# A change to a kernel

A Trainium2 kernel in raw Bass. Each change is traced through the code before it is run; then its result is given, and at the end why.

## The inputs

From the reference program:

~~~python
D_MODEL = 1024
BATCH = 1
SEQ = 1024
DEPTH = 1
D_MIX = D_MODEL
RWKV_HEAD = 64
RWKV_HEADS = 8
RWKV_WIDTH = RWKV_HEADS * RWKV_HEAD
DECAY_LORA = 64
ICLR_LORA = 64
GATE_LORA = 128
MLA_HEADS = 8
MLA_NOPE = 64
MLA_ROPE = 32
MLA_V = 64
MLA_WIDTH = MLA_HEADS * MLA_V
Q_LORA = 384
KV_LORA = 256
ROPE_BASE = 10000.0
ATTN_BLOCK = 128
D_FF = 4 * D_MODEL
ALPHA = (2 * DEPTH) ** 0.25
BETA = (8 * DEPTH) ** -0.25
LN_EPS = 1e-5
RMS_EPS = 1e-6
GN_EPS = 64e-5
RWKV_SPLITS = [RWKV_WIDTH, RWKV_WIDTH, RWKV_WIDTH, DECAY_LORA, ICLR_LORA, GATE_LORA]
MLA_SPLITS = [Q_LORA, KV_LORA, MLA_ROPE]
RWKV_COLS = sum(RWKV_SPLITS)
MLA_COLS = sum(MLA_SPLITS)
IN_COLS = RWKV_COLS + MLA_COLS
kernel_name = "hymba_rwkv7_mla_deepnorm_layer"
_drawn_inputs = setup_inputs
def setup_inputs(seed: int = 0) -> dict:
    key = jax.random.key(seed)
    ks = jax.random.split(key, 26)
    f32 = jnp.float32
    nrm = lambda k, shape, s: jax.random.normal(k, shape, f32) * s
    L = DEPTH
    x = jax.random.normal(ks[0], (BATCH, SEQ, D_MODEL), f32)
    offset = jax.random.randint(ks[1], (BATCH, 1), 0, 4096, dtype=jnp.int32)
    positions = (offset + jnp.arange(SEQ, dtype=jnp.int32)[None, :]).astype(jnp.int32)
    return {
        "x": x,
        "positions": positions,
        "w_in": nrm(ks[2], (L, D_MODEL, IN_COLS), D_MODEL ** -0.5),
        "shift_mu": jax.random.uniform(ks[3], (L, RWKV_COLS), f32),
        "decay_w0": jax.random.uniform(ks[4], (L, RWKV_WIDTH), f32, -5.0, 1.0),
        "decay_w2": nrm(ks[5], (L, DECAY_LORA, RWKV_WIDTH), 0.1),
        "iclr_a0": nrm(ks[6], (L, RWKV_WIDTH), 0.5),
        "iclr_a2": nrm(ks[7], (L, ICLR_LORA, RWKV_WIDTH), 0.1),
        "gate_g2": nrm(ks[8], (L, GATE_LORA, RWKV_WIDTH), GATE_LORA ** -0.5),
        "k_k": 0.85 + nrm(ks[9], (L, RWKV_WIDTH), 0.05),
        "k_a": 1.0 + nrm(ks[10], (L, RWKV_WIDTH), 0.05),
        "r_k": nrm(ks[11], (L, RWKV_HEADS, RWKV_HEAD), 0.1),
        "lnx_g": 1.0 + nrm(ks[12], (L, RWKV_WIDTH), 0.1),
        "lnx_b": nrm(ks[13], (L, RWKV_WIDTH), 0.01),
        "q_norm_g": 1.0 + nrm(ks[14], (L, Q_LORA), 0.1),
        "w_uq": nrm(ks[15], (L, Q_LORA, MLA_HEADS * (MLA_NOPE + MLA_ROPE)), Q_LORA ** -0.5),
        "kv_norm_g": 1.0 + nrm(ks[16], (L, KV_LORA), 0.1),
        "w_ukv": nrm(ks[17], (L, KV_LORA, MLA_HEADS * (MLA_NOPE + MLA_V)), KV_LORA ** -0.5),
        "w_out": nrm(ks[18], (L, D_MIX, D_MODEL), BETA * D_MIX ** -0.5),
        "ln1_g": 1.0 + nrm(ks[19], (L, D_MODEL), 0.1),
        "ln1_b": nrm(ks[20], (L, D_MODEL), 0.01),
        "w_ffn1": nrm(ks[21], (L, D_MODEL, D_FF), D_MODEL ** -0.5),
        "w_ffn2": nrm(ks[22], (L, D_FF, D_MODEL), BETA * D_FF ** -0.5),
        "ln2_g": 1.0 + nrm(ks[23], (L, D_MODEL), 0.1),
        "ln2_b": nrm(ks[24], (L, D_MODEL), 0.01),
    }
def setup_inputs(seed=0):
    import zlib
    import numpy as np
    out = dict(_drawn_inputs(seed))
    spreads = {}
    factors = {'decay_w2': 5.632,
     'k_k': 61.592,
     'k_a': 17.667,
     'lnx_g': 8.275,
     'lnx_b': 64.0,
     'q_norm_g': 8.0,
     'kv_norm_g': 7.917,
     'ln1_b': 5.671,
     'ln2_b': 5.711}
    for name, (base, spread) in spreads.items():
        noise = np.random.default_rng([zlib.crc32(name.encode()), seed]).standard_normal(out[name].shape)
        drawn = base * np.exp(spread * noise) if base else spread * noise
        out[name] = __import__('jax').numpy.asarray(drawn.astype(out[name].dtype))
    for name, factor in factors.items():
        out[name] = (out[name] * factor).astype(out[name].dtype)
    return out
~~~

## The kernel

This version passes the check below. Parts that the changes do not touch are left out, as marked.

~~~python
from contextlib import ExitStack
import numpy as np
import concourse.bass as bass
from concourse import mybir
ALU = mybir.AluOpType
ACT = mybir.ActivationFunctionType
F32 = mybir.dt.float32
F32R = mybir.dt.float32r
I32 = mybir.dt.int32
AX_X = mybir.AxisListType.X
P = 128
D = 1024
S = 1024
# ... lines 14 to 17 left out
HD = 64
ROPE = 32
RW = NH * HD
RT = RW // P
# ... lines 22 to 24 left out
T_R, T_K, T_V, T_WA, T_G, T_CQ, T_CKV, T_PE = 0, 4, 8, 12, 13, 14, 17, 19
# ... lines 26 to 28 left out
CH = 64
GROUP = 32
NC_ = S // CH
# ... lines 32 to 51 left out
class Steps:
    def __init__(self, sem):
        self.sem, self.base, self.n = sem, 0, 0
    def on(self, eng):
        self.eng, self.base, self.n = eng, self.base + self.n, 0
        return self
    def mark(self, ins):
        ins.then_inc(self.sem, 1)
        self.n += 1
        return self.n
# ... lines 62 to 65 left out
        self.base, self.n = self.start + trip * per, 0
    def leave(self, trips):
        assert self.n == self.per, f"the body marks {self.n} steps"
        self.base, self.n = self.start + trips * self.per, 0
# ... lines 70 to 72 left out
    def at(self, name, kb, shape, dtype=F32):
        return self.nc.alloc_sbuf_tensor_at(name, shape, dtype, offset=BASE + int(kb * KB))
def sems(nc, ctx, *names):
    return [ctx.enter_context(nc.semaphore(n)) for n in names]
# ... lines 77 to 87 left out
def clear_released(nc):
    numbers = sorted(nc.released_uncleared_semaphores)
    runs = [i for i in range(len(numbers)) if i == 0 or numbers[i] != numbers[i - 1] + 1] + [len(numbers)]
    with nc.Block() as block:
        @block.sync
        def _(sp):
            for a, b in zip(runs, runs[1:]):
                sp.sem_clear(range(numbers[a], numbers[b - 1] + 1))
def head_sums(nc, out, square, ones_block, group):
    rows = slice(GROUP * group, GROUP * (group + 1))
    return nc.tensor.matmul(out[rows, :], ones_block[:, 0:P:P // GROUP], square, start=True, stop=True)
def spread_rows(nc, out, head_rows, values, group):
    rows = slice(GROUP * group, GROUP * (group + 1))
# ... lines 101 to 115 left out
def input_projection(nc, mem, k, t, x, w_in, positions):
# ... lines 117 to 122 left out
    hT, cols, ident, ps = k.hT, k.cols, k.ident, k.ps
# ... lines 124 to 127 left out
    SECOND_BANK = (4, 5, 6, 7, 1, 3, 4, 5)
# ... lines 129 to 135 left out
    k.r_d, k.key_d, k.v_d, k.cum_d, k.kk_d, k.beta_d = (
        dram(n, [P, RT, S]) for n in ("r_d", "key_d", "v_d", "cum_d", "kk_d", "beta_d"))
# ... lines 138 to 151 left out
    beta = [mem.at(f"beta_tile{j}", kb, [P, NC_, CH]) for j, kb in enumerate((26, 82))]
    kk = mem.at("kk_tile", 30, [P, NC_, CH])
    rate = mem.at("rate", 34, [P, S])
    undecay = mem.at("undecay_tile", 34, [P, NC_, CH])
    cum = mem.at("cum_tile", 74, [P, NC_, CH])
# ... lines 157 to 162 left out
    LATENTS = ((T_CQ, QLT, C_QG, QL), (T_CKV, KVLT, C_KVG, KVL))
    Z, A_, W, X = 4, 6, 6, 4
    SUM_BANK = (0, 0, 2, 2)
    pe32, sw32, rot64 = slice(64, 96), slice(96, 128), slice(64, 128)
    own = (slice(0, 64), slice(64, P))
# ... lines 168 to 177 left out
    NORM_ROWS = (slice(0, 64), slice(64, P), slice(0, P))
# ... lines 179 to 182 left out
    with ExitStack() as ctx:
# ... lines 184 to 211 left out
        def _(sp):
# ... lines 213 to 299 left out
        def _(pe):
            mm = nc.tensor.matmul
# ... lines 302 to 427 left out
        def _(act):
            A = nc.scalar.activation
            for n in range(2 * KT):
                g, kt = divmod(n, KT)
                act.wait_ge(xT_ready, n + 1)
                bank = SECOND_BANK[kt] if g else kt
# ... lines 434 to 452 left out
            def key_root(n):
# ... lines 454 to 456 left out
                rows = NORM_ROWS[n]
# ... lines 458 to 497 left out
            for n, (tile0, tiles, _, _) in enumerate(LATENTS):
# ... lines 499 to 502 left out
                A(square[:, n:n + tiles, :], hT[:, tile0:tile0 + tiles, :], ACT.Square).then_inc(squared, 1)
# ... lines 504 to 509 left out
            A(hT[0:64, T_WA, :], hT[0:64, T_WA, :], ACT.Tanh).then_inc(tanh_done, 1)
# ... lines 511 to 543 left out
            for raw, hi, _ in (k.w_rot, k.w_key):
                A(hi[:], raw[:], ACT.Copy).then_inc(up_hi, 1)
            evict(TRIPS - 1, 1)
            act.wait_ge(val_in, 16 * KVLT)
            A(k.w_val[1][:], k.w_val[0][:], ACT.Copy).then_inc(val_hi, 1)
        @block.vector
        def _(dve):
# ... lines 551 to 559 left out
            def mix(j, n):
# ... lines 561 to 563 left out
                V.scalar_tensor_tensor(dst, flat(2 * j)[:, 0:S - 1], cols[:, C_MU + slab:C_MU + slab + 1], dst,
                                       ALU.mult, ALU.add).then_inc(h_mixed[j], 1)
# ... lines 566 to 590 left out
            def add_squares():
                for j in range(2):
                    dve.wait_ge(h_mixed[j], 3)
                for n, (_, tiles, _, _) in enumerate(LATENTS):
                    dve.wait_ge(squared, n + 1)
                    for c in range(1, tiles):
                        if c > 1:
                            step.wait()
                        ins = V.tensor_tensor(square[:, n, :], square[:, n, :], square[:, n + c, :], ALU.add)
# ... lines 600 to 602 left out
            def rotate_key():
# ... lines 604 to 609 left out
                V.tensor_tensor(key_rot[pe32, :], key_rot[pe32, :], turns[pe32, :], ALU.add).then_inc(rotated, 1)
# ... lines 611 to 613 left out
            def normalise(n):
                step.wait()
                tile0, tiles, gain, _ = LATENTS[n]
# ... lines 617 to 631 left out
            def decay_sum(c):
# ... lines 633 to 641 left out
                V.tensor_tensor_scan(all_of(cum), reset[:], all_of(logw), 0.0, ALU.mult, ALU.add).then_inc(cum_done, 1)
# ... lines 643 to 655 left out
            def decay_keys(c):
                dve.wait_ge(decayed, 2 * c + 1)
                dve.wait_ge(beta_done, c + 1)
                V.tensor_tensor(kk[:, :, 1:CH], kk[:, :, 1:CH], decay[:, :, 0:CH - 1], ALU.mult).then_inc(keys_decayed, 1)
# ... lines 660 to 676 left out
            for g in range(2):
                cut = slice(g * HALF, (g + 1) * HALF)
                for kt in range(KT):
                    bank = SECOND_BANK[kt] if g else kt
# ... lines 681 to 688 left out
            V.tensor_scalar(keep[:], cols[:, C_MU:C_MU + SLABS], -1.0, 1.0, ALU.mult, ALU.add).then_inc(keep_done, 1)
# ... lines 690 to 712 left out
        def _(pool):
            G = nc.gpsimd
            def blend(c):
                pool.wait_ge(key_rate, c + 1)
                pool.wait_ge(kk_done, c + 1)
                G.tensor_tensor(hT[:, T_K + c, :], hT[:, T_K + c, :], rate[:], ALU.mult).then_inc(blend_done, 1)
            def undecay_beta(c):
                pool.wait_ge(decayed, 2 * c + 2)
                pool.wait_ge(beta_done, c + 1)
                G.tensor_tensor(beta[c % 2][:], beta[c % 2][:], undecay[:], ALU.mult).then_inc(beta_ready, 1)
# ... lines 723 to 725 left out
def mla(nc, mem, k, t):
    input_projection(nc, mem, k, t, *k.layer_in)
    hT, ident, ones, ps = k.hT, k.ident, k.ones, k.ps
# ... lines 729 to 746 left out
    solved = [mem.at(f"solved{c}", kb, [P, SB, SB]) for c, kb in enumerate((18, 34))]
    outer = mem.at("outer", 30, [P, NB, 256])
    k.own_merge = mem.at("own_merge", 111, [P, 12, CH], I32)
# ... lines 750 to 760 stand in the diff
    cos4, sin4 = mem.at("cos4", 191, [P, S]), mem.at("sin4", 203, [P, S])
    rope_a, rope_b = mem.at("rope_a", 22, [P, S]), mem.at("rope_b", 30, [P, S])
# ... lines 763 to 765 left out
    k.att_q = [mem.at(n, kb, [P, HALF]) for n, kb in (("att_late", 203), ("att_early", 205))]
# ... lines 767 to 782 left out
    A = (0, 1)
# ... lines 784 to 818 left out
    STAGE = {name: (n % 2, n) for n, name in enumerate(STAGED)}
    def pieces(name):
        kind, i = name
        j, _ = STAGE[name]
        rows = ROPE if kind == "rope" else HD
# ... lines 824 to 845 left out
    with ExitStack() as ctx:
        solve_in, solve_done, x_out, small_in, first_in = sems(
# ... lines 848 to 853 left out
            nc, ctx, "b_late_made", "b_rot_out", "b_turn_in", "b_turned", "b_rot_sum", "b_staged_hi", "b_staged_lo",
            "b_values_taken", "b_late_hi", "b_late_lo", "b_last_hi")
# ... lines 856 to 862 stand in the diff
        pv_done = sems(nc, ctx, "b_pv_late", "b_pv_early")
        y_done = sems(nc, ctx, "b_y_late", "b_y_early")
# ... lines 865 to 868 left out
        def _(sp):
# ... lines 870 to 876 left out
            def stage_leaves(name, of, done):
                _, n = STAGE[name]
# ... lines 879 to 913 left out
            for h in range(NH - 1):
# ... lines 915 to 920 left out
                if h == 4:
# ... lines 922 to 924 left out
                    for dst, src in ((hT[:, T_K:T_K + RT, :], k.key_d), (hT[:, T_R:T_R + RT, :], k.r_d),
                                     (k.kk_all[:], k.kk_d)):
                        sp.dma_start(dst, src).then_inc(reloaded, 16)
                    for p in range(2):
                        own = slice(64 * p, 64 * p + 64)
                        sp.dma_start(k.own_merge[own, :, :], t["merge"][own, :, own]).then_inc(small_in, 16)
                        sp.dma_start(k.eye[own, :], t["ident"][own, own]).then_inc(small_in, 16)
                    sp.dma_start(k.mask[:], t["chunk_mask"]).then_inc(small_in, 16)
                if h == 5:
                    sp.wait_ge(solve_done, 1 + NB)
# ... lines 935 to 949 stand in the diff
                            sp.dma_start(dst[own, :, :], matrices(x)[:, 0, p].rearrange("c r j -> r c j"))\
                                .then_inc(first_in, 16)
                rows = slice(64 * (h % 2), 64 * (h % 2) + 64)
# ... lines 953 to 956 left out
                for c in range(2):
                    for dst, src in ((ym_hi, k.att_hi), (ym_lo, k.att_lo)):
                        for a in range(2):
                            part = src[64 * c:64 * c + 64, 2 * P * a:2 * P * (a + 1)].rearrange("p (t q) -> p t q", t=2)
                            sp.dma_start(k.quarters(dst, rows, h // 2, c)[:, a, :, :].bitcast(F32), part.bitcast(F32))\
                                .then_inc(y_moved, 16)
# ... lines 963 to 971 stand in the diff
            def left(name):
                kind, i = name
# ... lines 974 to 1022 left out
            def scores(h, i):
# ... lines 1024 to 1026 left out
                rows = slice(qt * P, (qt + 1) * P)
# ... lines 1028 to 1054 left out
            def pv(h, g, kts):
# ... lines 1056 to 1064 left out
                base = (4, 0)[g]
# ... lines 1066 to 1119 left out
        def _(act):
            A_ = nc.scalar.activation
# ... lines 1122 to 1128 left out
            def stage_product(name):
# ... lines 1130 to 1133 left out
                A_(stage_hi[j][:], flat(PAIRS[pair]), ACT.Copy).then_inc(staged_hi, 1)
            def stage_late(h, b):
# ... lines 1136 to 1139 left out
                A_(stage_hi[j][:, halves[b]], ps[:, BANK_Y + b, :], ACT.Copy).then_inc((late_hi, staged_hi)[b], 1)
            def stage_rope(i):
                j = stage_free(("rope", i))
                act.wait_ge(rot_sum, i + 1)
                A_(stage_hi[j][:], rope_a[:], ACT.Copy).then_inc(staged_hi, 1)
            def rotary_out(i):
# ... lines 1146 to 1151 left out
                A_(rot_raw[:], flat(PAIRS[pair]), ACT.Copy).then_inc(rot_out, 1)
# ... lines 1153 to 1178 left out
            def y_out(h, g):
# ... lines 1180 to 1184 left out
                A_(k.att_q[g][:], ps[:, BANK_Y + g, :], ACT.Copy).then_inc(y_read[g], 1)
            def sweep(h):
                for i in range(TT):
# ... lines 1188 to 1202 left out
                    if h == NH - 1 and i == 6:
                        act.wait_ge(cum_in, 16)
                        act.wait_ge(x_out, 32 * NB)
                        A_(k.first_decay[:], k.cum_all[:, :, 0:CH], ACT.Exp, scale=-EXP_M05)
                        A_(k.first_undecay[:], k.cum_all[:, :, 0:CH], ACT.Exp, scale=EXP_M05).then_inc(first_exps, 1)
# ... lines 1208 to 1210 left out
            A_(w_nope[1][:], w_nope[0][:], ACT.Copy).then_inc(nope_hi, 1)
# ... lines 1212 to 1222 left out
            A_(w_last[:], w_nope[1][:, :, 2 * LATE[0][1]:2 * LATE[0][1] + 2, :], ACT.Copy).then_inc(last_hi, 1)
# ... lines 1224 to 1227 left out
        def _(dve):
            step = k.dve_steps.on(dve)
            V = nc.vector
            def rotate(i):
# ... lines 1232 to 1237 left out
                V.tensor_tensor(rope_a[:], rope_a[:], rope_b[:], ALU.add).then_inc(rot_sum, 1)
# ... lines 1239 to 1297 left out
            V.tensor_copy(ident_r[:], ident[:]).then_inc(causal_rr, 1)
# ... lines 1299 to 1318 left out
                    if i == 6:
                        invert(h, LATER)
            invert(NH - 1, EARLIER)
# ... lines 1322 to 1328 stand in the diff
            def head_leaves(h):
                if h:
                    pool.wait_ge(y_moved, 128 * h)
                for g in range(2):
                    part = slice(HALF // 2, HALF) if g == LATER else slice(0, HALF // 2)
                    y = k.att_q[g]
                    pool.wait_ge(y_read[g], h + 1)
                    G.tensor_tensor(k.att_out[:, part], y[:, 0:HALF // 2], y[:, HALF // 2:HALF], ALU.mult).then_inc(y_ready, 1)
                    pool.wait_ge(y_ready, 2 * h + g + 1)
                    G.tensor_tensor(k.att_hi[:, part], k.att_out[:, part], ones[:, 0:1].to_broadcast([P, HALF // 2]), ALU.mult)\
                        .then_inc(y_split, 1)
                    pool.wait_ge(y_split, 4 * h + 2 * g + 1)
                    G.tensor_tensor(k.att_lo[:, part], k.att_out[:, part], k.att_hi[:, part].bitcast(F32), ALU.subtract)\
                        .then_inc(y_split, 1)
            G.memset(zeros[:], 0.0).then_inc(zeroed, 1)
# ... lines 1344 to 1347 left out
            G.tensor_tensor(rope_a[:], rot_raw[:], cos4[:], ALU.mult).then_inc(turned, 1)
            pool.wait_ge(turn_in, P * 2)
            G.tensor_tensor(rope_b[:], rope_b[:], sin4[:], ALU.mult).then_inc(turned, 1)
            pool.wait_ge(turned, 4)
            G.tensor_tensor(rope_a[:], rope_a[:], rope_b[:], ALU.add).then_inc(rot_sum, 1)
# ... lines 1353 to 1363 left out
            for h in range(NH - 1):
# ... lines 1365 to 1370 left out
                if h == 4:
                    G.memset(solve[:].rearrange("p c a b -> p c (a b)")[:, :, 0:SB * SB:SB + 1], 1.0)\
# ... lines 1373 to 1375 left out
                    for c in range(NB):
                        G.tensor_copy(solved[c][:], solve[:, c, :, :].rearrange("p a b -> p b a")).then_inc(solve_done, 1)
SB = 32
NB = RT * 16 // SB
def matrices(x):
    return x.rearrange("(c m p r j) -> c m p r j", c=RT, m=NC_, p=2, j=CH)[:, :, :, 0:CH, :]
def rwkv_inputs(nc, mem, k, t):
# ... lines 1383 to 1389 stand in the diff
        size = -(-int(np.prod(shape[1:])) * 4 // 32) * 32 / KB
        for n in range(copies):
            if at[0] < 158 and at[0] + size > 142:
                at[0] = 158.0
            out.append(mem.at(f"{name}{n}", at[0], shape, dtype))
            at[0] += size
        return out if copies > 1 else out[0]
# ... lines 1397 to 1429 stand in the diff
            "d_y_out", "d_v_ready")
        base_in = sems(nc, ctx, "d_base_in0", "d_base_in1", "d_base_in2")
        gate_in, centred, w_out_in, late_left, early_left = sems(
            nc, ctx, "d_gate_in", "d_centred", "d_w_out_in", "d_late_left", "d_early_left")
        v_in = sems(nc, ctx, *(f"d_v_in{n}" for n in range(4)))
        block = ctx.enter_context(nc.Block())
        @block.sync
        def _(sp):
            def values(n):
                part = slice(n * S // 4, (n + 1) * S // 4)
                sp.dma_start(hT[:, T_V:T_V + RT, part], k.v_d[:, :, part]).then_inc(v_in[n], 16)
            values(0)
            for m in range(1, NC_):
                if m >= 3:
                    sp.wait_ge(sa_mm, m - 2)
                if m == 3:
                    for n in range(1, 4):
                        values(n)
                    sp.dma_start(k.gate[:], k.later).then_inc(gate_in, 16)
                for x, dst in ((k.inv_t_d, inv_t), (k.inv_d, inv), (k.low_d, low_t)):
# ... lines 1450 to 1455 stand in the diff
                sp.dma_start(k.wout_raw[j][:], k.w_out[4 + j]).then_inc(w_out_in, 16)
            sp.wait_ge(w_out_in, 48)
# ... lines 1458 to 1484 stand in the diff
                q = n % 2
                pe.wait_ge(tok_ready, n + 1)
# ... lines 1487 to 1530 stand in the diff
                    pe.wait_ge(late_left, 1)
# ... lines 1532 to 1550 stand in the diff
                    for p in range(2):
                        last = mm(ps[own[p], bank, cols(at + c)], lhsT[own[p], c, :], rhs_of[own[p], c, :],
                                  start=True, stop=True)
                return last
# ... lines 1555 to 1561 stand in the diff
                    first_product(m)
                if chain:
                    rhs_step(n)
                if ahead and m:
# ... lines 1566 to 1569 left out
                    first_product(m)
                if ahead:
# ... lines 1572 to 1584 stand in the diff
                stage(m, m > 0, m < NC_)
        @block.scalar
        def _(act):
            A = nc.scalar.activation
            def exp_step(m):
                if m >= 3:
                    act.wait_ge(kd_ready, m - 2)
                    act.wait_ge(state_ready, m - 1)
                A(decay[m % 3][:], cum[:, :, now(m)], ACT.Exp, scale=-EXP_M05)
                A(undecay[m % 2][:], cum[:, :, now(m)], ACT.Exp, scale=EXP_M05).then_inc(exps, 1)
            def product_out(n):
# ... lines 1596 to 1618 stand in the diff
                if 1 < m < NC_:
                    product_out(m)
                if m < NC_ - 1:
# ... lines 1622 to 1625 left out
                    product_out(m)
                if 0 < m < NC_:
# ... lines 1628 to 1633 stand in the diff
            step = k.dve_steps.on(dve)
            def r_step(m):
                if m >= 3:
                    dve.wait_ge(y_mm, m - 2)
                dve.wait_ge(exps, m)
                V.tensor_tensor(rd[m % 3][:], hT[:, T_R:T_R + RT, now(m)], decay[m % 3][:], ALU.mult)\
# ... lines 1640 to 1670 stand in the diff
                    dve.wait_ge(late_left, 1)
                    dve.wait_ge(early_left, 1)
                    for y, part in zip(k.att_q, (slice(HALF // 2, HALF), slice(0, HALF // 2))):
                        step.mark(V.tensor_tensor(k.att_out[:, part], y[:, 0:HALF // 2], y[:, HALF // 2:HALF], ALU.mult))
                elif n == 1:
                    step.wait()
                    step.mark(V.tensor_copy(k.att_hi[:], k.att_out[:]))
                    step.wait()
                else:
                    c = n - 2
                    src = slice(64 * c, 64 * c + 64)
                    wide = lambda x: x[src, :].rearrange("p (a t q) -> p a t q", a=2, t=2)
# ... lines 1683 to 1689 stand in the diff
            for m in range(NC_ + 1):
                if m:
                    rhs_out(m - 1)
                if 0 < m < NC_:
                    mask_step(m)
                if m < NC_:
                    dve.wait_ge(xt_mm, m + 1)
                    merged(inv_t[m % 3]).then_inc(xt_up, 1)
                if m:
# ... lines 1699 to 1704 stand in the diff
                    dve.wait_ge(kd_ready, NC_ // 2 - 1)
                    dot_of(nc, hT, k.cols, m - 9, slice(0, HALF))
        @block.gpsimd
        def _(pool):
            G = nc.gpsimd
            for m in range(1, NC_):
                if m >= 2:
# ... lines 1712 to 1718 stand in the diff
                                          hT[:, T_K + c, part], ALU.mult, ALU.mult)
def layer_norm_stats(nc, dve, step, rows, stats, mean_var):
    a = step.mark(nc.vector.bn_stats(stats[:, 0, :], rows[:, 0:HALF]))
    step.mark(nc.vector.bn_stats(stats[:, 1, :], rows[:, HALF:D]))
    step.wait()
    return nc.vector.bn_aggr(mean_var, stats[:].rearrange("p a n -> p (a n)"))
def rwkv_outputs(nc, mem, k, t):
    k.outputs_from = k.y_all
def mix_out(nc, mem, k, t):
    k.mix_args = t
def mix_ffn(nc, mem, k, t, out):
    ps, x1, ident = k.ps, k.x1, k.ident
# ... lines 1731 to 1741 left out
    hT, cols, y_all, ones_block = k.hT, k.cols, k.outputs_from, k.ones_block
# ... lines 1743 to 1772 left out
    STILL = {"p1": "a11", "p2": "a12", "p3": "s4", "p4": "a22", "p5": "s1", "p6": "s2", "p7": "s3"}
# ... lines 1774 to 1778 left out
    def quarters(kb, i, first=0):
# ... lines 1780 to 1832 left out
    STAGE = ((190, 194, 198, 202), (174, 178, 182, 70), (6, 10, 14, 18), (22, 26, 30, 34), (38, 42, 46, 50), (74, 78, 82, 86))
# ... lines 1834 to 1850 left out
    B_OF = ((0, 0), (0, 1), (1, 1), (0, 0), (1, 0), (1, 1), (1, 0))
# ... lines 1852 to 1859 left out
    PAIR_BANK = ((6, 0), (2, 4))
    banks = lambda b, n: ps[:, b:b + n, :]
    with ExitStack() as ctx:
# ... lines 1863 to 1873 left out
        w1_in, hi_w, lo_w, sums_w, prod, copied, sums_c, hid_done, sums_h = sems(
# ... lines 1875 to 1893 left out
        def _(sp):
# ... lines 1895 to 1904 left out
            sp.dma_start(gain1[:], t["ln"][0:1, :].to_broadcast([P, D])).then_inc(rows_in, 16)
            sp.dma_start(bias1[:], t["ln"][1:2, :].to_broadcast([P, D])).then_inc(rows_in, 16)
# ... lines 1907 to 1919 left out
            def load2(q):
# ... lines 1921 to 1927 left out
                rows, cols = B_OF[i]
# ... lines 1929 to 1962 left out
            for u in range(PLAIN, NU):
# ... lines 1964 to 1967 left out
                if u == NU - 1:
                    sp.wait_ge(prod, 7 * (NU - 1 - PLAIN))
# ... lines 1970 to 2007 left out
        def _(pe):
            def products(tt, kts):
                tok, bank = slice(tt * P, (tt + 1) * P), mix_bank(tt)
# ... lines 2011 to 2064 left out
            def plain(u, i, cut, kts):
# ... lines 2066 to 2069 left out
                _, a_hi, a_lo = (first_set, second_set)[u][0][i]
# ... lines 2071 to 2077 left out
            def one(u, name, kt):
                made, where = wset(u)
                i, j = where[STILL[name]]
                _, a_hi, a_lo = made[i]
# ... lines 2082 to 2087 left out
            def whole(u, name):
                i, _ = wset(u)[1][STILL[name]]
# ... lines 2090 to 2187 left out
            def pair(q, j, tt):
                i, p = divmod(q, NP)
                s = stage[q % RING]
                bank = PAIR_BANK[i % 2][tt // 2] + tt % 2
# ... lines 2192 to 2216 left out
        def _(act):
            A = nc.scalar.activation
            COPY = ACT.Copy
            def w_high(u, i):
                raw, hi, _ = wset(u)[0][i]
# ... lines 2222 to 2368 left out
        def _(dve):
# ... lines 2370 to 2435 left out
            def mix_in(tt):
                dve.wait_ge(x_in, 16 if tt < 4 else 32)
                dve.wait_ge(mix_mm, tt + 1)
                bank = mix_bank(tt)
# ... lines 2440 to 2489 left out
            def low_t(n, kt):
# ... lines 2491 to 2572 left out
            def read(i):
                dve.wait_ge(step_mm, NP * (i + 1))
                bank = PAIR_BANK[i % 2]
# ... lines 2576 to 2594 left out
            def base(n):
# ... lines 2596 to 2644 left out
        def _(pool):
            G = nc.gpsimd
# ... lines 2647 to 2722 left out
            def add(i):
# ... lines 2724 to 2739 left out
    mem = Memory(nc)
# ... lines 2741 to 2743 left out
    k.ident = mem.at("ident", 0, [P, P])
    k.cols = mem.at("cols", 0.5, [P, NCOLS])
    k.keep = mem.at("keep", 0.75, [P, SLABS])
    k.hT = mem.at("hT", 38, [P, SLABS, S])
    k.ym_hi = mem.at("ym_hi", 6, [P, RT, S], F32R)
    k.ym_lo = mem.at("ym_lo", 22, [P, RT, S], F32R)
    k.beta = mem.at("beta", 159, [P, RT, S])
    k.cum = mem.at("cum", 175, [P, RT, S])
# ... lines 2752 to 2759 left out
    k.merge = mem.at("merge", 153, [P, 12, P], I32)
# ... lines 2761 to 2776 left out
        k.ps = ctx.enter_context(nc.psum_tensor("banks", [P, 8, HALF], F32))
# ... lines 2778 to 2785 left out
def lay_out(i):
# ... lines 2787 to 2790 left out
    last = np.concatenate([np.zeros((D, HD), np.float32), pe, pe[:, swap]], axis=1)
# ... lines 2792 to 2801 left out
    cols = np.concatenate([
        columns(i["shift_mu"][0]), np.zeros((P, SLABS - T_CQ), np.float32)]
        + [columns(i[n][0].reshape(-1)) for n in ("decay_w0", "iclr_a0", "k_k", "k_a", "r_k", "lnx_g", "lnx_b",
                                                  "q_norm_g", "kv_norm_g")] + [rotary], axis=1)
# ... lines 2806 to 2809 left out
    merge = [(same & (rc // b % 2 == 1) & (cc // b == rc // b - 1)) for b in (1, 2, 4, 8, 16, 32)]
    merge = np.stack([m for mm in merge for m in (mm, mm.T)], axis=1).astype(np.int32)
# ... lines 2812 to 2835 left out
~~~

## The check

Each version is built for the chip and then run in the instruction-level simulator with its race detector on. The run must end, and the outputs must be finite and agree with the reference within bounds. A version can fail by a data race, a semaphore race, a deadlock, NaN or inf, wrong values, a read of memory that it has not written, or a refusal by the build. The simulator fills memory that was never written with NaN and refuses most reads of bytes that still belong to an earlier tile.

## Change 1, to the kernel above

~~~diff
--- before.py
+++ after.py
@@ -750,11 +750,11 @@
     k.eye = mem.at("eye", 114, [P, CH])
     k.mask = mem.at("mask", 114.25, [P, P])
     k.first_tiles = [mem.at(n, 115 + j, [P, RT, CH]) for j, n in enumerate(("inverse_t_0", "inverse_0", "low_t_0"))]
-    k.first_decay, k.first_undecay, k.first_kd, k.first_rd = (
-        mem.at(n, 86 + j, [P, RT, CH]) for j, n in enumerate(("decay_0", "undecay_0", "k_undecayed_0", "r_decayed_0")))
+    k.first_decay, k.first_undecay, k.first_rd = (
+        mem.at(n, 86 + j, [P, RT, CH]) for j, n in enumerate(("decay_0", "undecay_0", "r_decayed_0")))
+    k.first_kb = mem.at("k_and_beta_first", 90, [P, RT, 2, CH])
     k.first_v = mem.at("v_0", 85, [P, RT, CH])
     k.kk_all = mem.at("kk_all", 94, [P, RT, S])
-    k.beta_all = mem.at("beta_all", 142, [P, RT, S])
     k.cum_all = mem.at("cum_all", 174, [P, RT, S])
     blocks = lambda x, c: x.rearrange("(c n e) -> c n e", c=NB, n=P)[c][:, 0:SB * CH]\
         .rearrange("n (i j) -> n i j", j=CH)[:, :, 0:SB]
@@ -856,7 +856,6 @@
         stage_out = sems(nc, ctx, "b_stage_out0", "b_stage_out1")
         set_in = sems(nc, ctx, "b_set_in0", "b_set_in1", "b_set_in2")
         bias_ready, first_exps, head0_in, cum_in = sems(nc, ctx, "b_bias_ready", "b_first_exps", "b_head0_in", "b_cum_in")
-        beta_in, = sems(nc, ctx, "b_beta_in")
         s_done, exp_done, t_done = sems(nc, ctx, "b_s_done", "b_exp_done", "b_t_done")
         evicted = sems(nc, ctx, "b_evicted_dve", "b_evicted_act")
         inverse_ready = sems(nc, ctx, "b_inverse_late", "b_inverse_early")
@@ -935,15 +934,13 @@
                     for c in range(NB):
                         sp.dma_start(blocks(k.inv_t_d, c), solve[:, c, :, :]).then_inc(x_out, 16)
                         sp.dma_start(blocks(k.inv_d, c), solved[c][:]).then_inc(x_out, 16)
-                if h >= 5:
+                if h == 5:
                     sp.wait_ge(s_done, NU * (h + 1))
-                    if h == 5:
-                        sp.dma_start(k.cum_all[:], k.cum_d).then_inc(cum_in, 16)
-                    else:
-                        sp.dma_start(k.beta_all[:], k.beta_d).then_inc(beta_in, 16)
+                    sp.dma_start(k.cum_all[:], k.cum_d).then_inc(cum_in, 16)
                 if h == 6:
                     sp.wait_ge(x_out, 32 * NB)
                     sp.dma_start(k.first_v[:], k.v_d[:, :, 0:CH]).then_inc(first_in, 16)
+                    sp.dma_start(k.first_kb[:, :, 1, :], k.beta_d[:, :, 0:CH]).then_inc(first_in, 16)
                     for x, dst in zip((k.inv_t_d, k.inv_d, k.low_d), k.first_tiles):
                         for p in range(2):
                             own = slice(64 * p, 64 * p + 64)
@@ -963,9 +960,8 @@
             sp.wait_ge(y_moved, 128 * (NH - 1))
             sp.wait_ge(reloaded, 16 * 3)
             sp.wait_ge(cum_in, 16)
-            sp.wait_ge(beta_in, 16)
             sp.wait_ge(small_in, 16 * 5)
-            sp.wait_ge(first_in, 16 * 7)
+            sp.wait_ge(first_in, 16 * 8)
         @block.tensor
         def _(pe):
             mm = nc.tensor.matmul
@@ -1322,7 +1318,7 @@
             dve.wait_ge(reloaded, 16 * 3)
             dve.wait_ge(first_exps, 1)
             V.tensor_tensor(k.first_rd[:], hT[:, T_R:T_R + RT, 0:CH], k.first_decay[:], ALU.mult)
-            V.tensor_tensor(k.first_kd[:], hT[:, T_K:T_K + RT, 0:CH], k.first_undecay[:], ALU.mult)
+            V.tensor_tensor(k.first_kb[:, :, 0, :], hT[:, T_K:T_K + RT, 0:CH], k.first_undecay[:], ALU.mult)
         @block.gpsimd
         def _(pool):
             G = nc.gpsimd
@@ -1383,7 +1379,7 @@
     k.later, k.w_out = t["gate_g2"], t["w_out"]
 def rwkv_chunks(nc, mem, k):
     ident, ps = k.ident, k.ps
-    hT, cum, kk_all, beta, mask, merge = k.hT, k.cum_all, k.kk_all, k.beta_all, k.mask, k.own_merge
+    hT, cum, kk_all, mask, merge = k.hT, k.cum_all, k.kk_all, k.mask, k.own_merge
     at = [118.0]
     def new(name, shape, dtype=F32, copies=1):
         out = []
@@ -1397,33 +1393,37 @@
     tile = [P, RT, CH]
     decay = [k.first_decay] + new("decay", tile, copies=2)
     undecay = [k.first_undecay, new("undecay", tile)]
-    kd = [k.first_kd, new("k_undecayed", tile)]
+    kb = [k.first_kb, new("k_and_beta", [P, RT, 2, CH])]
     rd = [k.first_rd] + new("r_decayed", tile, copies=2)
-    ks = new("k_scores", [P, RT, 2, CH], copies=2)
-    bs = new("b_scores", tile, copies=2)
+    ka = new("k_scores", [P, 2, RT, CH], copies=2)
+    rb = new("y_scores", [P, 2, RT, CH], copies=2)
     inv_t, inv, low_t = ([first] + new(name, tile, copies=2)
                          for first, name in zip(k.first_tiles, ("inverse_t", "inverse", "low_t")))
-    bk_tok = new("bk_tok", [P, 2, RT, CH], copies=2)
-    v_tok = new("v_tok", tile, copies=2)
-    u = new("u", tile)
+    kb_tok = new("kb_tok", [P, RT, 2, CH], copies=2)
+    vu = new("vu", [P, 2, RT, CH], copies=2)
     state = new("state", tile, copies=2)
     prod = new("product", tile)
     rhs = new("rhs", tile)
+    base = new("rhs_base", tile)
+    y_part = new("y_part", tile)
     state_sum = new("state_sum", tile)
     assert at[0] <= 174, at
     k.y_all = y_all = mem.at("y_all", 94, [P, RT, S])
     centre = mem.at("centre", 114.75, [P, CH])
     LEVEL = 5
-    own = (slice(0, 64), slice(64, P))
-    B, K, A_, R = 0, 1, 0, 1
-    B_SA, B_RY, B_T1, B_X, B_KS, B_B, B_BKT, B_V = range(8)
-    Y0 = RT
+    own = key_rows, beta_rows = (slice(0, 64), slice(64, P))
+    B_RY, B_TX, B_SC, _, B_VU, _, B_KB, B_ST = range(8)
+    K, B = 0, 1
+    Y0 = X0 = A0 = RT
     cols = lambda c: slice(c * CH, (c + 1) * CH)
     view = lambda bank, n=RT, at=0: ps[:, bank, at * CH:(at + n) * CH].rearrange("p (c n) -> p c n", n=CH)
+    by_head = lambda bank, rows=slice(0, P), at=0: ps[rows, bank:bank + 2, at * CH:(at + RT) * CH]
     now = lambda m: slice(m * CH, (m + 1) * CH)
     with ExitStack() as ctx:
         exps, kd_ready, rd_ready, scores_mm, tr_done, sc_ready, tok_ready = sems(
             nc, ctx, "d_exps", "d_kd_ready", "d_rd_ready", "d_scores_mm", "d_tr_done", "d_sc_ready", "d_tok_ready")
+        beta_in = sems(nc, ctx, "d_beta_in0", "d_beta_in1")
+        base_mm, base_ready, part_ready = sems(nc, ctx, "d_base_mm", "d_base_ready", "d_part_ready")
         t1_mm, t1_out, xt_mm, xt_up = sems(nc, ctx, "d_t1_mm", "d_t1_out", "d_xt_mm", "d_xt_up")
         rhs_mm, rhs_ready, sa_mm, sa_ready, s_mm, state_ready, y_mm, y_out, v_ready = sems(
             nc, ctx, "d_rhs_mm", "d_rhs_ready", "d_sa_mm", "d_sa_ready", "d_s_mm", "d_state_ready", "d_y_mm",
@@ -1450,6 +1450,11 @@
                     for p in range(2):
                         sp.dma_start(dst[m % 3][own[p], :, :], matrices(x)[:, m, p].rearrange("c r j -> r c j"))\
                             .then_inc(base_in[m % 3], 16)
+                if m >= 2:
+                    sp.wait_ge(tr_done, m - 1)
+                sp.dma_start(kb[m % 2][:, :, B, :], k.beta_d[:, :, now(m)]).then_inc(beta_in[m % 2], 16)
+            sp.wait_ge(beta_in[0], 16 * ((NC_ - 1) // 2))
+            sp.wait_ge(beta_in[1], 16 * (NC_ // 2))
             sp.wait_ge(gate_in, 16)
             sp.wait_ge(state_ready, 12)
             for j in range(3):
@@ -1458,27 +1463,31 @@
         @block.tensor
         def _(pe):
             mm = nc.tensor.matmul
-            def rhs_step(n):
-                q, a = n % 2, n % 3
+            def base_step(n):
+                q = n % 2
                 pe.wait_ge(sc_ready, n + 1)
                 pe.wait_ge(v_ready, n + 1)
-                pe.wait_ge(state_ready, n + 1)
-                if n >= 1:
-                    pe.wait_ge(y_out, n)
                 for c in range(RT):
                     for p in range(2):
-                        mm(ps[own[p], B_RY, cols(c)], ks[q][own[p], c, A_, :], v_tok[q][own[p], c, :],
-                           start=True, stop=False)
+                        last = mm(ps[own[p], B_SC, cols(c)], ka[q][key_rows, p, c, :], vu[q][key_rows, p, c, :],
+                                  start=True, stop=True)
+                last.then_inc(base_mm, 1)
+            def rhs_step(n):
+                q = n % 2
+                pe.wait_ge(state_ready, n + 1)
+                for c in range(RT):
                     for p in range(2):
-                        last = mm(ps[own[p], B_RY, cols(c)], kk_all[own[p], c, now(n)], state[q][own[p], c, :],
-                                  start=False, stop=True)
+                        last = mm(ps[own[p], B_ST, cols(A0 + c)], kk_all[own[p], c, now(n)], state[q][own[p], c, :],
+                                  start=True, stop=True)
                 last.then_inc(rhs_mm, 1)
             def sa_step(n):
                 pe.wait_ge(rhs_ready, n + 1)
                 pe.wait_ge(xt_up, n + 1)
+                if n >= 1:
+                    pe.wait_ge(part_ready, n)
                 for c in range(RT):
                     for p in range(2):
-                        last = mm(ps[own[p], B_SA, cols(c)], inv_t[n % 3][own[p], c, :], rhs[own[p], c, :],
+                        last = mm(ps[beta_rows, B_VU + p, cols(c)], inv_t[n % 3][own[p], c, :], rhs[own[p], c, :],
                                   start=True, stop=True)
                 last.then_inc(sa_mm, 1)
             def state_step(n):
@@ -1487,44 +1496,48 @@
                 pe.wait_ge(sa_ready, n + 1)
                 for c in range(RT):
                     for p in range(2):
-                        mm(ps[own[p], B_SA, cols(c)], bk_tok[q][own[p], K, c, :], v_tok[q][own[p], c, :],
-                           start=True, stop=False)
-                    for p in range(2):
-                        last = mm(ps[own[p], B_SA, cols(c)], bk_tok[q][own[p], B, c, :], u[own[p], c, :],
-                                  start=False, stop=True)
+                        last = mm(ps[own[p], B_ST, cols(c)], kb_tok[q][:, c, p, :], vu[q][:, p, c, :],
+                                  start=True, stop=True)
                 last.then_inc(s_mm, 1)
             def y_step(n):
                 q, a = n % 2, n % 3
+                if n >= 1:
+                    pe.wait_ge(y_out, n)
                 for c in range(RT):
                     for p in range(2):
-                        mm(ps[own[p], B_RY, cols(Y0 + c)], state[q][own[p], c, :], rd[a][own[p], c, :],
-                           start=True, stop=False)
+                        mm(ps[own[p], B_RY, cols(c)], vu[q][:, p, c, :], rb[q][:, p, c, :], start=True, stop=True)
+                if n < NC_ - 1:
+                    pe.wait_ge(v_ready, n + 2)
+                for c in range(RT):
                     for p in range(2):
-                        mm(ps[own[p], B_RY, cols(Y0 + c)], v_tok[q][own[p], c, :], ks[q][own[p], c, R, :],
-                           start=False, stop=False)
-                    for p in range(2):
-                        last = mm(ps[own[p], B_RY, cols(Y0 + c)], u[own[p], c, :], bs[q][own[p], c, :],
-                                  start=False, stop=True)
+                        last = mm(ps[own[p], B_VU, cols(Y0 + c)], state[q][own[p], c, :], rd[a][own[p], c, :],
+                                  start=True, stop=True)
                 last.then_inc(y_mm, 1)
             def scores_step(m):
                 q, a = m % 2, m % 3
                 if m >= 1:
                     pe.wait_ge(kd_ready, m)
+                    pe.wait_ge(beta_in[q], 16 * ((m + 1) // 2))
                     pe.wait_ge(rd_ready, m)
                     pe.wait_ge(sc_ready, m)
+                    pe.wait_ge(base_ready, m)
                 for c in range(RT):
                     for p in range(2):
-                        mm(ps[own[p], B_KS, cols(2 * c + A_)], kd[q][own[p], c, :], kk_all[own[p], c, now(m)],
+                        mm(ps[key_rows, B_SC + p, cols(A0 + c)], kb[q][own[p], c, K, :], kk_all[own[p], c, now(m)],
                            start=True, stop=True)
                     for p in range(2):
-                        mm(ps[own[p], B_KS, cols(2 * c + R)], kd[q][own[p], c, :], rd[a][own[p], c, :],
+                        mm(ps[key_rows, B_SC + p, cols(c)], kb[q][own[p], c, K, :], rd[a][own[p], c, :],
                            start=True, stop=True)
                     for p in range(2):
-                        last = mm(ps[own[p], B_B, cols(c)], beta[own[p], c, now(m)], rd[a][own[p], c, :],
+                        last = mm(ps[beta_rows, B_SC + p, cols(c)], kb[q][own[p], c, B, :], rd[a][own[p], c, :],
                                   start=True, stop=True)
                 last.then_inc(scores_mm, 1)
             def transposes(m):
                 q = m % 2
+                if m == 0:
+                    pe.wait_ge(centred, 1)
+                if m == 1 or m and m % 4 == 0:
+                    pe.wait_ge(v_in[m // 4], 16)
                 if m >= 1:
                     pe.wait_ge(tok_ready, m)
                 else:
@@ -1532,19 +1545,11 @@
                     pe.wait_ge(early_left, 1)
                 for c in range(RT):
                     for p in range(2):
-                        mm(ps[own[p], B_BKT, cols(B * RT + c)], beta[own[p], c, now(m)], k.eye[own[p], :],
-                           start=True, stop=True)
-                    for p in range(2):
-                        mm(ps[own[p], B_BKT, cols(K * RT + c)], kd[q][own[p], c, :], k.eye[own[p], :],
-                           start=True, stop=True)
-                if m == 0:
-                    pe.wait_ge(centred, 1)
-                if m == 1 or m and m % 4 == 0:
-                    pe.wait_ge(v_in[m // 4], 16)
+                        v = hT[own[p], T_V + c, now(m)] if m else k.first_v[own[p], c, :]
+                        mm(ps[key_rows, B_VU + p, cols(c)], v, centre[own[p], :], start=True, stop=True)
                 for c in range(RT):
-                    for p in range(2):
-                        v = hT[own[p], T_V + c, now(m)] if m else k.first_v[own[p], c, :]
-                        last = mm(ps[own[p], B_V, cols(c)], v, centre[own[p], :], start=True, stop=True)
+                    last = nc.tensor.transpose(ps[:, B_KB, c * P:(c + 1) * P],
+                                               kb[q][:, c, :, :].rearrange("p a n -> p (a n)"), ident[:])
                 last.then_inc(tr_done, 1)
             def product(bank, lhsT, rhs_of, at=0):
                 for c in range(RT):
@@ -1555,7 +1560,8 @@
             def first_product(m):
                 z = m % 3
                 pe.wait_ge(base_in[z], 96 * (m // 3 + (z > 0)))
-                product(B_T1, low_t[z], inv[z]).then_inc(t1_mm, 1)
+                pe.wait_ge(xt_up, m)
+                product(B_TX, low_t[z], inv[z]).then_inc(t1_mm, 1)
             def stage(m, chain, ahead):
                 n, z = m - 1, m % 3
                 if ahead and m > 1:
@@ -1572,13 +1578,15 @@
                     pe.wait_ge(t1_out, m + 1)
                     if m >= 1:
                         pe.wait_ge(xt_up, m)
-                    product(B_X, prod, inv_t[z]).then_inc(xt_mm, 1)
+                    product(B_TX, prod, inv_t[z], X0).then_inc(xt_mm, 1)
                     if m:
                         transposes(m)
                 if chain:
                     state_step(n)
                     y_step(n)
-            product(B_T1, low_t[0], inv[0]).then_inc(t1_mm, 1)
+                if ahead:
+                    base_step(m)
+            product(B_TX, low_t[0], inv[0]).then_inc(t1_mm, 1)
             scores_step(0)
             transposes(0)
             for m in range(NC_ + 1):
@@ -1596,23 +1604,29 @@
                 act.wait_ge(t1_mm, n + 1)
                 if n >= 1:
                     act.wait_ge(xt_mm, n)
-                A(prod[:], view(B_T1), ACT.Copy).then_inc(t1_out, 1)
+                A(prod[:], view(B_TX), ACT.Copy).then_inc(t1_out, 1)
             def u_step(n):
                 act.wait_ge(sa_mm, n + 1)
-                if n >= 1:
-                    act.wait_ge(y_mm, n)
-                A(u[:], view(B_SA), ACT.Copy).then_inc(sa_ready, 1)
+                A(vu[n % 2][beta_rows, :, :, :].rearrange("p a c n -> p a (c n)"), by_head(B_VU, beta_rows), ACT.Copy)\
+                    .then_inc(sa_ready, 1)
             def y_leave(n):
                 act.wait_ge(y_mm, n + 1)
-                A(y_all[:, :, now(n)], view(B_RY, at=Y0), ACT.Copy).then_inc(y_out, 1)
+                if n >= 1:
+                    act.wait_ge(y_out, n)
+                A(y_part[:], view(B_VU, at=Y0), ACT.Copy).then_inc(part_ready, 1)
+            def base_out(n):
+                act.wait_ge(base_mm, n + 1)
+                if n >= 1:
+                    act.wait_ge(rhs_ready, n)
+                A(base[:], view(B_SC), ACT.Copy).then_inc(base_ready, 1)
             def tokens_step(m):
                 act.wait_ge(tr_done, m + 1)
                 if m >= 2:
                     act.wait_ge(y_mm, m - 1)
-                A(v_tok[m % 2][:], view(B_V), ACT.Copy).then_inc(v_ready, 1)
-                A(bk_tok[m % 2][:].rearrange("p a c n -> p (a c) n"), view(B_BKT, 2 * RT), ACT.Copy)\
-                    .then_inc(tok_ready, 1)
-            A(k.att_q[0][:], ps[:, B_BKT, :], ACT.Copy).then_inc(late_left, 1)
+                A(vu[m % 2][key_rows, :, :, :].rearrange("p a c n -> p a (c n)"), by_head(B_VU, key_rows), ACT.Copy)\
+                    .then_inc(v_ready, 1)
+                A(kb_tok[m % 2][:].rearrange("p c a n -> p (c a n)"), ps[:, B_KB, :], ACT.Copy).then_inc(tok_ready, 1)
+            A(k.att_q[0][:], ps[:, 6, :], ACT.Copy).then_inc(late_left, 1)
             product_out(0)
             tokens_step(0)
             for m in range(NC_ + 1):
@@ -1628,6 +1642,8 @@
                     tokens_step(m)
                 if m:
                     y_leave(m - 1)
+                if m < NC_:
+                    base_out(m)
         @block.vector
         def _(dve):
             V = nc.vector
@@ -1640,31 +1656,36 @@
                     .then_inc(rd_ready, 1)
             def rhs_out(n):
                 dve.wait_ge(rhs_mm, n + 1)
+                dve.wait_ge(base_ready, n + 1)
                 if n >= 1:
                     dve.wait_ge(sa_mm, n)
-                V.tensor_copy(rhs[:], view(B_RY)).then_inc(rhs_ready, 1)
+                V.tensor_tensor(rhs[:], base[:], view(B_ST, at=A0), ALU.add).then_inc(rhs_ready, 1)
             def state_out(n):
                 dve.wait_ge(s_mm, n + 1)
-                step.mark(V.tensor_tensor(state_sum[:], state[n % 2][:], view(B_SA), ALU.add))
+                step.mark(V.tensor_tensor(state_sum[:], state[n % 2][:], view(B_ST), ALU.add))
                 step.wait()
                 if n >= 1:
                     dve.wait_ge(y_mm, n)
                 V.tensor_tensor(state[1 - n % 2][:], state_sum[:],
                                 decay[n % 3][:, :, CH - 1:CH].to_broadcast([P, RT, CH]), ALU.mult)\
                     .then_inc(state_ready, 1)
+            def y_sum(n):
+                dve.wait_ge(part_ready, n + 1)
+                V.tensor_tensor(y_all[:, :, now(n)], y_part[:], view(B_RY), ALU.add).then_inc(y_out, 1)
             def merged(x):
                 m01 = merge[:, 2 * LEVEL + 1:2 * LEVEL + 2, :].to_broadcast([P, RT, CH])
-                return V.copy_predicated(x[:], m01, view(B_X))
+                return V.copy_predicated(x[:], m01, view(B_TX, at=X0))
             def mask_step(m):
                 q = m % 2
                 dve.wait_ge(scores_mm, m + 1)
                 if m >= 2:
                     dve.wait_ge(y_mm, m - 1)
-                both = mask[:].rearrange("p (o n) -> p o n", o=1).to_broadcast([P, RT, P])
-                until = mask[:, CH:P].rearrange("p (o n) -> p o n", o=1).to_broadcast([P, RT, CH])
-                V.tensor_tensor(ks[q][:].rearrange("p c a t -> p c (a t)"),
-                                ps[:, B_KS, :].rearrange("p (c n) -> p c n", n=P), both, ALU.mult)
-                V.tensor_tensor(bs[q][:], view(B_B), until, ALU.mult).then_inc(sc_ready, 1)
+                ahead = mask[key_rows, 0:CH].rearrange("p (o i n) -> p o i n", o=1, i=1).to_broadcast([CH, 2, RT, CH])
+                until = mask[:, CH:P].rearrange("p (o i n) -> p o i n", o=1, i=1).to_broadcast([P, 2, RT, CH])
+                V.tensor_tensor(ka[q][key_rows, :, :, :],
+                                by_head(B_SC, key_rows, A0).rearrange("p a (c n) -> p a c n", n=CH), ahead, ALU.mult)
+                V.tensor_tensor(rb[q][:], by_head(B_SC).rearrange("p a (c n) -> p a c n", n=CH), until, ALU.mult)\
+                    .then_inc(sc_ready, 1)
             def last_head_split(n):
                 rows, tile = slice(HD, P), RT - 1
                 if n == 0:
@@ -1683,7 +1704,7 @@
                     step.mark(V.tensor_copy(k.quarters(k.ym_hi, rows, tile, c), wide(k.att_out)))
                     step.mark(V.tensor_tensor(k.quarters(k.ym_lo, rows, tile, c), wide(k.att_out),
                                               wide(k.att_hi).bitcast(F32), ALU.subtract))
-            V.tensor_copy(k.att_q[1][:], ps[:, B_V, :]).then_inc(early_left, 1)
+            V.tensor_copy(k.att_q[1][:], ps[:, 7, :]).then_inc(early_left, 1)
             V.tensor_scalar(centre[:], k.eye[:], -1.0 / HD, None, ALU.add).then_inc(centred, 1)
             V.memset(state[0][:], 0.0).then_inc(state_ready, 1)
             mask_step(0)
@@ -1699,6 +1720,8 @@
                     state_out(m - 1)
                 if m < NC_ - 1:
                     r_step(m + 1)
+                if m:
+                    y_sum(m - 1)
                 if 5 <= m < 9:
                     last_head_split(m - 5)
                 if 9 <= m < 9 + RT:
@@ -1712,7 +1735,7 @@
                     pool.wait_ge(tr_done, m - 1)
                     pool.wait_ge(scores_mm, m - 1)
                 pool.wait_ge(exps, m)
-                G.tensor_tensor(kd[m % 2][:], hT[:, T_K:T_K + RT, now(m)], undecay[m % 2][:], ALU.mult)\
+                G.tensor_tensor(kb[m % 2][:, :, K, :], hT[:, T_K:T_K + RT, now(m)], undecay[m % 2][:], ALU.mult)\
                     .then_inc(kd_ready, 1)
 def dot_of(nc, hT, cols, c, part):
     return nc.vector.scalar_tensor_tensor(hT[:, T_K + c, part], hT[:, T_R + c, part], cols[:, C_RK + c:C_RK + c + 1],
~~~

### Trace

1. The diff in order:
- mla allocations: `first_rd` moves to 88 KiB, new `first_kb` goes at 90, and `first_kd` and `beta_all` go.
- mla semaphores and SP: `beta_in` goes, the h == 6 wait on `s_done` goes, and a DMA of chunk 0's beta is added (`first_in` 7 to 8).
- DVE writes the K half of `first_kb`.
- rwkv_chunks tiles: `kb`, `ka`, `rb`, `kb_tok`, `vu`, `base`, `y_part`.
- Banks: RY 0, TX 1, SC 2 and 3, VU 4 and 5, KB 6, ST 7.
- SP: beta is streamed per chunk with `beta_in[m % 2]`.
- PE: `base_step` is new; rhs, sa, state, y, scores, transposes and products use other banks.
- ACT: `u_step`, `y_leave`, `base_out`, `tokens_step`. DVE: `rhs_out`, `y_sum`, `mask_step`. Pool: writes `kb`.

2. Space in rwkv_chunks. From 118: decay 120, undecay 121, kb 123, rd 125, ka 129, rb 133, inv_t 135, inv 137, low_t 139. kb_tok0 ends at 141; kb_tok1 would end at 143, past 142, so it jumps to 158–160. Then vu 164, state 166, prod 167, rhs 168, base 169, y_part 170, state_sum 171. The assert of 174 holds.

3. Beta stream. m=1 fills kb[1]. m=2 waits `tr_done` 1, so transposes(0) has left kb[0]. m=15 waits 14. PE waits `16 * ((m + 1) // 2)`: m=1 16 on sem 1, m=2 16 on sem 0, m=3 32 on sem 1, m=15 128. The final waits are 112 and 128, matching 7 and 8 DMAs. Two DMAs on one semaphore cannot be in flight together, because the later one waits for transposes that follow the scores wait. The K half from Pool and the B half from the DMA are disjoint 256-byte runs. Closed.

4. Can row tiles collide in a bank? The Trainium skill's PSUM page says two TensorE writes from different row tiles may not share a bank and quadrant at once. In scores, p=0 (row 0) writes bank 2 and p=1 (row 64) writes bank 3. sa and the v transposes likewise use 4 + p. `base_step` has both p on row tile 0, bank 2. `y_step` p=1 writes bank 4, partitions 64–127, from row 64, where sa p=0 wrote from row 0. `state_step` waits `sa_ready`, and the next sa waits `part_ready` n, so both orders are fixed. In bank 7, rhs (64 rows) and state (128 rows) alternate through `sa_ready` and `state_ready`. Closed.

5. Readers against PE:
- Bank 2: `base_step(m)` waits `sc_ready` m+1; `scores_step(m)` waits `base_ready` m.
- Bank 1: X waits `t1_out` m+1; `first_product(m)` waits `xt_up` m.
- Bank 4: `y_step(n)` waits `v_ready` n+2, the key-row read. ACT's beta-row read while transposes write key rows is in other quadrants.
- Bank 0: `y_step` waits `y_out` n, which is `y_sum(n-1)`.
- Bank 6: transposes wait `tok_ready` m, and `late_left` at 0. Bank 7's old contents leave under `early_left`.
All ordered.

6. Accumulation. Every product is now `start=True, stop=True` on its own columns. A later start in the bank clears bits, not data, by the skill's PSUM page. No group spans two matmuls, so nothing is lost.

7. Layout. The transpose of kb[:, c] puts K tokens on 0–63 and beta tokens on 64–127, with columns (p, n); kb_tok[:, c, p] matches. vu has v on key rows and u on beta rows, and rb has the same order, so state = K'v + B'u and y = vu' rb. `ka` pairs with vu's key rows. `mask_step` operands have three free dims, as `wide` has in the old code.

8. Buffer reuse. vu key rows: `tokens_step(m)` waits `y_mm` m-1. Beta rows: `u_step(n)` follows `sa_mm` n+1, which follows `part_ready` n and so `y_mm` n. `base` waits `rhs_ready` m. `y_part` waits `y_out` n. `y_all` overlays `kk_all` chunk n, whose last reader, `rhs_step(n)`, is long complete.

9. Deadlock? Trip 1: scores(1) needs `base_ready` 1 from ACT trip 0, fed by `base_step(0)` at the end of stage 0. rhs_out(0) needs the same. `y_step(0)` needs `v_ready` 2 from tokens(1), which precedes `y_leave(0)` on ACT. `base_out(1)` needs rhs_out(0), early in DVE trip 1. At trip 8 the same holds. At trip 16, y_step(15) skips `v_ready` and y_sum(15) follows y_leave(15). No cycle in the printed lines.

10. The removed `s_done` wait at h == 6. The h == 5 wait remains, and its printed user at h == 6 was `beta_all` at 142. Slots 115–118 lie beside slots loaded at h == 4. The occupants are in left-out lines; nothing printed shows a conflict.

11. Who owns 90–92 KiB? hT starts at 38 with 4 KiB per slab: T_R 38–54, T_K 54–70, T_V 70–86, T_WA (12) 86–90, T_G (13) 90–94, T_CQ from 94. `first_kb` is `RT*2*CH*4` = 2048 bytes at 90, which is `hT[:, T_G, 0:512]`. The old tiles filled 86–90 exactly, the finished T_WA slab, and `kk_all` starts at 94.

12. Is T_G still needed? `k.gate` is loaded from `k.later` = `gate_g2` only during rwkv_chunks, so the gate product comes later and needs the 128 gate activations of all tokens. The spill list (`r_d, key_d, v_d, cum_d, kk_d, beta_d`) has no gate, and the reloads into `hT` are key, r and v only. `mix_ffn` takes `k.hT`. The old map put `first_v` at 85, inside T_V, rather than at 90. All this points to live gate data there. The mixing lines are left out, so a copy elsewhere is not excluded.

13. Effect if live. The h == 6 DMA writes beta into it and DVE writes K. Streaming then rewrites kb[0] up to m=14. The later gate product would use finite beta and key values for tokens 0–511. The blocks' ends separate these accesses, so the fault would be wrong output rather than a race.

14. Weighing. Chunk scheduling, banks and counts close; the riskiest ordered access is `y_step` on bank 4, closed by `part_ready` and `v_ready`. The placement of `first_kb` on the T_G slab is the one serious fault found, certain on every schedule if the slab is live. The forecast is wrong values, with real doubt from the unprinted gate lines.

Verdict before the run: it gives wrong values (chance of passing: 47 in 100).

### Result

The version read memory that it had not written, or went out of bounds.

~~~text
RuntimeError: Attempt to read data for sbuf tensor hT_52 (id: 9) accessed memory that's potentially conflicting with
  - k_and_beta_first_2245 (line 74, 
~~~

## Trying a fix

Steps 11 and 12 found it: `k_and_beta_first` at 90 KiB owns T_G bytes when a left-out line reads `hT`; the message is cut before that line. The 2 KiB need the slot `beta_all` vacated at 142, after its `s_done` wait, with DVE ordered behind it through `first_in`.

~~~diff
--- before.py
+++ after.py
@@ -753,5 +753,5 @@
     k.first_decay, k.first_undecay, k.first_rd = (
         mem.at(n, 86 + j, [P, RT, CH]) for j, n in enumerate(("decay_0", "undecay_0", "r_decayed_0")))
-    k.first_kb = mem.at("k_and_beta_first", 90, [P, RT, 2, CH])
+    k.first_kb = mem.at("k_and_beta_first", 142, [P, RT, 2, CH])
     k.first_v = mem.at("v_0", 85, [P, RT, CH])
     k.kk_all = mem.at("kk_all", 94, [P, RT, S])
@@ -935,6 +935,7 @@
                         sp.dma_start(blocks(k.inv_t_d, c), solve[:, c, :, :]).then_inc(x_out, 16)
                         sp.dma_start(blocks(k.inv_d, c), solved[c][:]).then_inc(x_out, 16)
+                if h >= 5:
+                    sp.wait_ge(s_done, NU * (h + 1))
                 if h == 5:
-                    sp.wait_ge(s_done, NU * (h + 1))
                     sp.dma_start(k.cum_all[:], k.cum_d).then_inc(cum_in, 16)
                 if h == 6:
@@ -1319,4 +1320,5 @@
             dve.wait_ge(first_exps, 1)
             V.tensor_tensor(k.first_rd[:], hT[:, T_R:T_R + RT, 0:CH], k.first_decay[:], ALU.mult)
+            dve.wait_ge(first_in, 16 * 8)
             V.tensor_tensor(k.first_kb[:, :, 0, :], hT[:, T_K:T_K + RT, 0:CH], k.first_undecay[:], ALU.mult)
         @block.gpsimd
~~~

The passing version held `beta_all` at 142–158 from the same wait through every chunk, and `new` still skips that range, so 142–144 should be free and T_G stays whole. The eight `first_in` DMAs are issued without waiting for the last DVE product, so the added wait closes no cycle. The doubt is a second fault in the new bank schedule, which rests partly on left-out stage lines and which the first fault may have hidden. Chance of passing: 77 in 100.

The patched version passed the check.

The pass confirms that taking `first_kb` off T_G ends the refusal; neither added wait was tested alone, and the patched version was not run on a chip. The patch cures the fault and keeps the per-chunk beta stream. It gives up the removal of the h == 6 `s_done` wait, and DVE now waits for all eight `first_in` DMAs, though its product reads none of their data. Putting `first_kb` at 88 and moving `first_rd` to 142, with its DVE write ordered behind the earlier use of those bytes, would be another place to mend; it was not run. The line that reads `hT` and the tiles that use 142 to 144 earlier in `mla` are in left-out lines, so the need for the two waits rests on them.

## Why change 1 failed

Most reads may not touch bytes that another tile has since taken; the rule comes from the stated check. Before the change, the four 1 KiB first tiles filled exactly 86 to 90, the `T_WA` slab, and beta had its own space from 142, so none of these tiles lay on `T_G`.

A chip has no such check; if the reader is the gate product, as is likely, it would take beta and key values as gate activations, hence harm (not run).

The trace in hindsight. Steps 11 and 12 reached the place and the bytes. Step 13 went wrong: "The blocks' ends separate these accesses, so the fault would be wrong output rather than a race." It weighed only a race against wrong values, and never applied the check's own sentence, that the simulator "refuses most reads of bytes that still belong to an earlier tile". Most such reads are refused before any output is compared, so step 14's forecast of wrong values should have been a refused read.

Step 3 says two beta DMAs on one semaphore are kept apart "because the later one waits for transposes that follow the scores wait"; that is right, through `tr_done`. Step 12's "The old map put `first_v` at 85, inside T_V" is also right.

Step 2 lists where each group of tiles ends, in KiB: decay 120, undecay 121, kb 123, and so on. Those ends, the jump of `kb_tok1` to 158 and the final 171 are right. The patched version keeps them and passes, so the counts and bank order that the trace closed raised no second fault.

To carry over. When a tile is placed by fixed address on part of a larger tensor, find which slab it covers and whether that slab is still read under its old name without being rewritten under it first; in this checker most such reads fail as a conflict before values are compared.
